# A change to a kernel

A Trainium2 kernel in Tile for eight cores. Each change is traced through the code before it is run; then its result is given, and at the end why.

## The inputs

From the reference program:

~~~python
D_MODEL = 1024
BATCH = 1
SEQ = 256
DEPTH = 2
D_MIX = D_MODEL
GLA_HEADS = 4
GLA_DV = D_MIX // 2 // GLA_HEADS
GLA_DK = GLA_DV // 2
GLA_RANK = 16
GLA_GATE_NORM = 16.0
HG_HEADS = 4
HG_DK = 128
HG_DV = D_MIX // 2 // HG_HEADS
CHUNK = 64
D_FF_DENSE = 2816
N_EXPERTS = 8
TOP_K = 2
D_FF_EXPERT = 3584
PLE_DIM = 256
EPS = 1e-6
HEAD_EPS = 1e-5
F_MIN = 1e-6
GLA_QK = GLA_HEADS * GLA_DK
GLA_V = GLA_HEADS * GLA_DV
HG_K = HG_HEADS * HG_DK
HG_V = HG_HEADS * HG_DV
IN_SPLIT_SIZES = (GLA_QK, GLA_QK, GLA_V, GLA_V, GLA_RANK, GLA_RANK,
                  HG_K, HG_K, HG_K, HG_V, HG_V)
D_IN_PROJ = sum(IN_SPLIT_SIZES)
kernel_name = "hybrid_gla_hgrn2_moe_bidir_encoder"
_drawn_inputs = setup_float32
def setup_float32(seed: int = 0) -> dict:
    key = jax.random.key(0)
    ks = jax.random.split(key, 24)
    f32 = jnp.float32
    def nrm(k, shape, fan_in):
        return jax.random.normal(k, shape, f32) * (fan_in ** -0.5)
    def gain(k, shape):
        return 1.0 + 0.05 * jax.random.normal(k, shape, f32)
    n_dense = (DEPTH + 1) // 2
    n_moe = DEPTH // 2
    return {
        "x": jax.random.normal(ks[0], (BATCH, SEQ, D_MODEL), f32),
        "p": jax.random.normal(ks[1], (DEPTH, BATCH, SEQ, PLE_DIM), f32),
        "w_in": nrm(ks[2], (DEPTH, D_MODEL, D_IN_PROJ), D_MODEL),
        "gla_wg2": nrm(ks[3], (DEPTH, 2, GLA_RANK, GLA_QK), GLA_RANK),
        "gla_bg": 0.1 * jax.random.normal(ks[4], (DEPTH, 2, GLA_QK), f32),
        "hg_lb_logits": jax.random.normal(ks[5], (DEPTH, 2, HG_K), f32),
        "gla_onorm": gain(ks[6], (DEPTH, GLA_DV)),
        "hg_onorm": gain(ks[7], (DEPTH, HG_DV)),
        "w_out": nrm(ks[8], (DEPTH, D_MIX, D_MODEL), D_MIX),
        "norm_mix": gain(ks[9], (DEPTH, D_MODEL)),
        "norm_ffn": gain(ks[10], (DEPTH, D_MODEL)),
        "w_dense_gate": nrm(ks[11], (n_dense, D_MODEL, D_FF_DENSE), D_MODEL),
        "w_dense_up": nrm(ks[12], (n_dense, D_MODEL, D_FF_DENSE), D_MODEL),
        "w_dense_down": nrm(ks[13], (n_dense, D_FF_DENSE, D_MODEL), D_FF_DENSE),
        "w_router": nrm(ks[14], (n_moe, D_MODEL, N_EXPERTS), D_MODEL),
        "w_exp_gate": nrm(ks[15], (n_moe, N_EXPERTS, D_MODEL, D_FF_EXPERT), D_MODEL),
        "w_exp_up": nrm(ks[16], (n_moe, N_EXPERTS, D_MODEL, D_FF_EXPERT), D_MODEL),
        "w_exp_down": nrm(ks[17], (n_moe, N_EXPERTS, D_FF_EXPERT, D_MODEL), D_FF_EXPERT),
        "w_ple_proj": nrm(ks[18], (DEPTH, PLE_DIM, D_MODEL), PLE_DIM),
        "w_ple_gate": nrm(ks[19], (DEPTH, D_MODEL, D_MODEL), D_MODEL),
        "norm_ple": gain(ks[20], (DEPTH, D_MODEL)),
        "norm_final": gain(ks[21], (D_MODEL,)),
    }
def setup_float32(seed=0):
    import zlib
    import numpy as np
    out = dict(_drawn_inputs(seed))
    spreads = {}
    factors = {}
    for name, (base, spread) in spreads.items():
        noise = np.random.default_rng([zlib.crc32(name.encode()), seed]).standard_normal(out[name].shape)
        drawn = base * np.exp(spread * noise) if base else spread * noise
        out[name] = __import__('jax').numpy.asarray(drawn.astype(out[name].dtype))
    for name, factor in factors.items():
        out[name] = (out[name] * factor).astype(out[name].dtype)
    return out
def setup_inputs():
    return {k: jnp.asarray(v).astype(jnp.bfloat16) for k, v in setup_float32(0).items()}
~~~

## The kernel

This version passes the check below. Parts that the changes do not touch are left out, as marked.

~~~python
import numpy as np
import concourse.bass as bass
from concourse import mybir
BF = mybir.dt.bfloat16
F32 = mybir.dt.float32
AF = mybir.ActivationFunctionType
ALU = mybir.AluOpType
EX = ("core_a", "core_b", "hbm")
GROUPS = [list(range(8))]
D = 1024
HALVES = (64, 32, 16, 8, 4)
def input_shard_spec():
    return {
        "w_dense_gate": (None, None, EX),
        "w_dense_up": (None, None, EX),
        "w_dense_down": (None, EX, None),
        "w_exp_gate": (None, EX, None, None),
        "w_exp_up": (None, EX, None, None),
        "w_exp_down": (None, EX, None, None),
    }
def _decay_consts():
    T = 256
    s = np.arange(T)[:, None]
    t = np.arange(T)[None, :]
    def level(h):
        a = (t // (2 * h)) * 2 * h
        up = t >= a + h
        return np.where(up, (s >= a + h) & (s <= t), (s > t) & (s <= a + h - 1)).astype(np.float32)
    def pair(h):
        return ((s // (2 * h) == t // (2 * h)) & (s % (2 * h) < h) & (t % (2 * h) >= h)).astype(np.float32)
    r = (t // 4) * 4 + 1
    diag = ((s > r) & (s <= t)).astype(np.float32) - ((s > t) & (s <= r)).astype(np.float32)
    lv = [level(h) for h in HALVES]
    m = [pair(h) for h in HALVES] + [((s // 4 == t // 4) & (s <= t)).astype(np.float32)]
    cross = level(128)
    out = []
    for d in range(2):
        f = (lambda a: a) if d == 0 else (lambda a: a[::-1, ::-1])
        lo = lambda a: f(a)[:128, :128]
        hi = lambda a: f(a)[128:, 128:]
        cols = [lo(-diag), lo(cross)] + [lo(a) for a in lv] + [lo(diag)]
        cols += [lo(-diag), hi(cross), lo(lv[0]), lo(lv[1])]
        cols += [lo(a) for a in m[:4]]
        for j in range(2):
            cols += [np.full((128, 128), float(j != d), np.float32), lo(m[4]), lo(m[5])]
        on = np.ones((128, 128), np.float32)
        on[:, 0] = d == 0
        on[:, 1] = d == 1
        cols += [on]
        out.append(np.concatenate(cols, axis=1))
    return np.stack(out)
def kernel(tc, ins, outs):
# ... lines 53 to 56 left out
    NPL = 23
    CAP = 96
# ... lines 59 to 61 left out
    iotc = nc.inline_tensor(np.tile(np.arange(256, dtype=np.float32), (128, 1)), name="iota_const")
# ... lines 63 to 73 left out
    ):
        nc.scalar.preload_act_table_set("natural_log_exp_and_others")
        jobs = []
        def dma(out, in_):
            jobs.append((out, in_))
        def issue(n=None, after=None):
            for i in range(len(jobs) if n is None else n):
                o, a = jobs.pop(0)
                d = nc.sync.dma_start(out=o, in_=a)
                if i == 0 and after is not None:
                    tc.add_manual_dep(
                        d.ins, after.ins.name, mybir.DependencyInfo(mybir.DependencyClass.Sync, mybir.DependencyReason.DATA), reason="loads beside the exchange"
                    )
        sdma = nc.scalar.dma_start
        def yone():
            return pp.tile([128, 512], F32, name="y", tag="y", bufs=2)
        def one():
            return pp.tile([128, 512], F32, name="b", tag="b", bufs=6)
        recv_o = [keep.tile([128, 8, 3, 32], BF, name=f"recv_o{l}") for l in range(2)]
        recv_v = [keep.tile([128, 8, 8, 32], BF, name="recv_v")] * 2
        recv_p = [keep.tile([128, 8, 8, 32], BF, name="recv_p")] * 2
        recv_u = keep.tile([128, 8, 8, 32], BF, name="recv_u")
        recv_f = recv_u[:].rearrange("p k r t -> p k (r t)")
        xt = wk.tile([128, 2, 1024], BF, name="xt", tag="t4a")
        nc.sync.dma_start(out=xt[:, 0, :], in_=ins["x"][0, 0:128, :])
        sdma(out=xt[:, 1, :], in_=ins["x"][0, 128:256, :])
        def load_win(l):
            w = wp.tile([128, 8, 784], BF, name="win", tag="win")
            src = ins["w_in"][l].rearrange("(k p) c -> p k c", p=128)
            segs = [
                (0, 16, 1536 + dirn * 16),
                (144, 128, 2080 + head * 128 + dirn * 512),
                (16, 64, 256 + head * 64),
                (80, 64, head * 64),
                (272, 128, 1568 + head * 128),
                (656, 128, 1024 + head * 128 + dirn * 2592),
                (400, 128, 512 + head * 128),
                (528, 128, 3104 + head * 128),
            ]
            g2 = wp.tile([128, 64], BF, name="wg2", tag="wg2")
            for i, (o, n, c) in enumerate(segs):
                dma(out=w[:, :, o : o + n], in_=src[:, :, bass.ds(c, n)])
                if i == 1:
                    dma(out=g2[0:16, :], in_=ins["gla_wg2"][l, bass.ds(dirn, 1), :, bass.ds(head * 64, 64)].rearrange("o r c -> (o r) c"))
                    dma(out=g2[16:17, :], in_=ins["gla_bg"][l, bass.ds(dirn, 1), bass.ds(head * 64, 64)])
            return w, g2
        def load_square(name, l, tag):
            w = wp.tile([128, 8, 1024], BF, name=tag, tag=tag)
            src = ins[name][l].rearrange("(k p) c -> p k c", p=128)
            for i in range(4):
                dma(out=w[:, 2 * i : 2 * i + 2, :], in_=src[:, 2 * i : 2 * i + 2, :])
            return w
        def load_ple(l):
            pj = wp.tile([128, 2, 1024], BF, name="wplp", tag="wplp")
            dma(out=pj[:], in_=ins["w_ple_proj"][l].rearrange("(k p) c -> p k c", p=128))
            return load_square("w_ple_gate", l, "wple"), pj
        idn = keep.tile([128, 128], BF, name="idn")
        sdma(out=idn[:], in_=eye[:, :])
        rows = keep.tile([128, 128], BF, name="rows")
        wide = keep.tile([128, 512], BF, name="wide")
# ... lines 134 to 146 left out
        dc = keep.tile([128, NPL, 128], BF, name="dc")
        dma(out=dc[:], in_=dcon[bass.ds(dirn, 1)].rearrange("o s (a t) -> (o s) a t", t=128))
        xown = wk.tile([32, 1024], BF, name="xown", tag="hid")
        dma(out=xown[:], in_=ins["x"][0, bass.ds(pid * 32, 32), :])
        pown = wk.tile([32, 2, 256], BF, name="pown", tag="st")
        dma(out=pown[:], in_=ins["p"][:, 0, bass.ds(pid * 32, 32), :].rearrange("l t c -> t l c"))
        lbrows = keep.tile([1, 2, 128], BF, name="lbrows")
        lbcols = keep.tile([2, 128], BF, name="lbcols")
        lsrc = ins["hg_lb_logits"][:, bass.ds(dirn, 1), bass.ds(head * 128, 128)]
        dma(out=lbcols[:], in_=lsrc.rearrange("l o c -> (l o) c"))
        dma(out=lbrows[:], in_=lsrc.rearrange("l o c -> o l c"))
        sel = keep.tile([128, 8], F32, name="sel")
        dma(out=sel[:], in_=selc[bass.ds(pid, 1)].rearrange("o p e -> (o p) e"))
        wr = keep.tile([128, 8, 8], BF, name="wr")
        dma(out=wr[:], in_=ins["w_router"][0].rearrange("(k p) e -> p k e", p=128))
        tri = keep.tile([128, 128], BF, name="tri")
        dma(out=tri[:], in_=tric[:, :])
        iot = keep.tile([128, 256], F32, name="iot")
        dma(out=iot[:], in_=iotc[:, :])
        wout0 = load_square("w_out", 0, "wout")
        wdg = wp.tile([128, 8, 352], BF, name="wdg")
        dma(out=wdg[:], in_=ins["w_dense_gate"][0].rearrange("(k p) f -> p k f", p=128))
        wdu = wp.tile([128, 8, 352], BF, name="wdu")
        dma(out=wdu[:], in_=ins["w_dense_up"][0].rearrange("(k p) f -> p k f", p=128))
        wdd = wp.tile([128, 3, 1024], BF, name="wdd")
        dma(out=wdd[:, 0:2, :], in_=ins["w_dense_down"][0, 0:256, :].rearrange("(k p) c -> p k c", p=128))
        dma(out=wdd[0:96, 2, :], in_=ins["w_dense_down"][0, 256:352, :])
        issue()
        ones = keep.tile([128, 128], BF, name="ones")
        nc.vector.memset(ones[:], 1.0)
        onesd = keep.tile([128, 128], BF, name="onesd")
        nc.vector.memset(onesd[:], 1.0 / 1024)
        onesv = keep.tile([128, 128], BF, name="onesv")
        nc.vector.memset(onesv[:], 1.0 / 128)
        epsD = keep.tile([128, 1], F32, name="epsD")
        nc.vector.memset(epsD[:], 1e-6)
        epsH = keep.tile([128, 1], F32, name="epsH")
        nc.vector.memset(epsH[:], 1e-5)
        vecs = keep.tile([128, 128], F32, name="vecs")
        mixw = keep.tile([128, 16], F32, name="mixw")
        def warm(n):
            p = one()
            for i in range(n):
                nc.tensor.matmul(p[:], onesd[:], wide[:], start=True, stop=True)
        nmix = lambda l, k: mixw[:, 8 * l + k : 8 * l + k + 1]
        nffn = lambda l: vecs[:, 16 + 8 * l : 24 + 8 * l]
        nple = lambda l: vecs[:, 32 + 8 * l : 40 + 8 * l]
        nfin = vecs[:, 48:56]
        def rstd_of(ps, eps, dst, scale=1.0):
            nc.scalar.activation(dst, ps, AF.Ln, bias=eps, scale=scale)
            nc.scalar.activation(dst, dst, AF.Exp, scale=-0.5)
        ss = wk.tile([128, 2], F32, name="ss")
        junk = wk.tile([128, 1024], BF, name="junk", tag="t2a")
        junk2 = wk.tile([128, 1024], BF, name="junk2", tag="t4c")
        warm(26)
# ... lines 202 to 205 left out
        rs = wk.tile([128, 2], F32, name="rs")
        rstd_of(ss[:], epsD[:], rs[:], scale=1.0 / 1024)
        nc.vector.tensor_copy(mixw[:], pt[:, 0:16])
        xs = wk.tile([128, 2, 1024], BF, name="xs", tag="t4c")
        for j in range(2):
            nc.vector.tensor_scalar(xs[:, j, :], xt[:, j, :], rs[:, j : j + 1], None, ALU.mult)
        uT = wk.tile([128, 8, 256], BF, name="uT", tag="t4b")
# ... lines 213 to 220 left out
        hres = keep.tile([128, 8, 32], F32, name="hres")
        hf = hres[:].rearrange("p k t -> p (k t)")
        pT = keep.tile([128, 2, 2, 32], BF, name="pT")
        lbc = keep.tile([128, 4], F32, name="lbc")
        lbt = keep.tile([128, 4, 128], F32, name="lbt")
        def own_tokens():
            pt = one()
            for k in range(8):
                nc.tensor.matmul(pt[:, 32 * k : 32 * k + 32], xown[:, 128 * k : 128 * k + 128], idn[0:32, 0:32], start=True, stop=True)
            nc.vector.tensor_copy(hf, pt[:, 0:256])
            pt = one()
            for l in range(2):
                for k in range(2):
                    c = 32 * (2 * l + k)
                    nc.tensor.matmul(pt[:, c : c + 32], pown[:, l, 128 * k : 128 * k + 128], idn[0:32, 0:32], start=True, stop=True)
            nc.scalar.copy(pT[:].rearrange("p a b t -> p (a b t)"), pt[:, 0:128])
        def lower_bounds():
            pt = one()
            nc.tensor.matmul(pt[:, 0:2], lbcols[:], idn[0:2, 0:2], start=True, stop=True)
            nc.vector.tensor_copy(lbc[:, 2:4], pt[:, 0:2])
            nc.vector.tensor_tensor(lbc[:, 0:1], lbc[:, 2:3], lbc[:, 3:4], ALU.subtract)
            nc.vector.tensor_scalar(lbc[:, 0:1], lbc[:, 0:1], 40.0, -40.0, ALU.min, ALU.max)
            nc.scalar.activation(lbc[:, 1:2], lbc[:, 0:1], AF.Exp)
            nc.vector.tensor_scalar(lbc[:, 2:3], lbc[:, 1:2], 1.0, None, ALU.add)
            nc.vector.reciprocal(lbc[:, 2:3], lbc[:, 2:3])
            nc.vector.tensor_tensor(lbc[:, 3:4], lbc[:, 1:2], lbc[:, 2:3], ALU.mult)
            pt = one()
            nc.tensor.matmul(pt[:, 0:256], ones[0:1, :], lbrows[:].rearrange("p a b -> p (a b)"), start=True, stop=True)
            nc.vector.tensor_copy(lbt[:, 0:2, :].rearrange("p a b -> p (a b)"), pt[:, 0:256])
            nc.vector.tensor_tensor(lbt[:, 0, :], lbt[:, 0, :], lbt[:, 1, :], ALU.subtract)
            nc.vector.tensor_scalar(lbt[:, 0, :], lbt[:, 0, :], 40.0, -40.0, ALU.min, ALU.max)
            nc.scalar.activation(lbt[:, 1, :], lbt[:, 0, :], AF.Exp)
            nc.vector.tensor_scalar(lbt[:, 2, :], lbt[:, 1, :], 1.0, None, ALU.add)
            nc.vector.reciprocal(lbt[:, 2, :], lbt[:, 2, :])
            nc.vector.tensor_tensor(lbt[:, 3, :], lbt[:, 1, :], lbt[:, 2, :], ALU.mult)
        def local_norm(wvec, dst):
            sq = wk2.tile([128, 8, 32], BF, name="sq")
            nc.vector.tensor_tensor(sq[:], hres[:], hres[:], ALU.mult)
            p = one()
            for k in range(8):
                nc.tensor.matmul(p[:, 0:32], onesd[:], sq[:, k, :], start=k == 0, stop=k == 7)
            rr = wk2.tile([128, 32], F32, name="rr")
            rstd_of(p[:, 0:32], epsD[:], rr[:])
            hw = wk2.tile([128, 8, 32], F32, name="hw")
            nc.gpsimd.tensor_tensor(hw[:], hres[:], wvec.unsqueeze(2).to_broadcast([128, 8, 32]), ALU.mult)
            return nc.vector.tensor_tensor(dst, hw[:], rr[:].unsqueeze(1).to_broadcast([128, 8, 32]), ALU.mult)
        def mixer(l, u, win, g2, wout):
            mm = nc.tensor.matmul
            as3 = lambda a: a.rearrange("p (s t) -> p s t", t=32)
            send = wk2.tile([128, 8, 3, 32], BF, name="send")
# ... lines 271 to 277 left out
            glr = wk2.tile([32, 256], BF, name="glr")
# ... lines 279 to 289 left out
            gm = wk2.tile([128, 3, 128], F32, name="gm")
# ... lines 291 to 294 left out
            gg = wk2.tile([128, 2, 64], BF, name="gg")
            nc.vector.tensor_tensor(gg[:].rearrange("p a b -> p (a b)"), gm[:, 0, :], gm[:, 2, :], ALU.subtract)
            zz = [wk.tile([128, 1024], F32, name=n, tag=n) for n in ("z", "e", "sg")]
            z, e, sg = zz
            gh = wk2.tile([128, 2, 128], BF, name="gh")
# ... lines 300 to 306 left out
            else:
                nc.scalar.activation(sg[:, t4], sg[:, t4], AF.Exp, scale=-1.0)
                s3 = sg[:, t4].rearrange("p (a b) -> p a b", a=2)
                nc.vector.tensor_tensor(s3, s3, lbt[:, 3:4, :].to_broadcast([128, 2, 128]), ALU.mult)
                nc.vector.tensor_tensor(s3, s3, lbt[:, 2:3, :].to_broadcast([128, 2, 128]), ALU.add)
                nc.vector.tensor_scalar(sg[:, t4], sg[:, t4], 1e-6, None, ALU.max)
                nc.scalar.activation(ghf, sg[:, t4], AF.Ln)
            gkq = wk2.tile([128, 3, 128], BF, name="gkq")
            nc.vector.tensor_copy(gkq[:, 0:2, :].rearrange("p a b -> p (a b)"), pk[:, 0:256])
            nc.scalar.activation(gkq[:, 2, :], pk[:, 256:384], AF.Copy, scale=0.125)
            pf = one()
            for o, c0 in ((0, 144), (256, 272)):
                for k in range(8):
                    mm(pf[:, o : o + 256], win[:, k, c0 : c0 + 128], u(k), start=k == 0, stop=k == 7)
            hq = wk2.tile([128, 256], BF, name="hq")
            hk = wk2.tile([128, 256], BF, name="hk")
# ... lines 323 to 330 left out
            def exps(pes, lw, j, n, pos):
                mm(pes[0], lw, dc[:, 0:4, :] if j == 0 else dc[:, 8:12, :], start=True, stop=True, **pos)
                mm(pes[1], lw, dc[:, 4:8, :], start=True, stop=True, **pos)
            pe = [yone(), yone()]
            for j in range(2):
                exps([p[64 * j : 64 * j + 64, :] for p in pe], gg[:, j, :], j, 64, dict(tile_position=(0, 64 * j)))
            for j in range(2):
                mm(pk[64 * j : 64 * j + 64, 384:512], gg[:, 1 - j, :], dc[:, 9 if j == 0 else 1, :], start=True, stop=True, tile_position=(0, 64 * j))
            ee = wk2.tile([128, 8, 128], BF, name="ee", bufs=3)
            for i in range(2):
                nc.scalar.activation(ee[:, 4 * i : 4 * i + 4, :].rearrange("p a b -> p (a b)"), pe[i][:], AF.Exp, scale=1.0 / 16)
            ex = wk2.tile([128, 128], BF, name="ex")
            nc.scalar.activation(ex[:], pk[:, 384:512], AF.Exp, scale=1.0 / 16)
            ehg = []
            for j in range(2):
                pe = [yone(), yone()] if j else [one(), one()]
                exps([p[:] for p in pe], gh[:, j, :], j, 128, {})
                eh = wk2.tile([128, 8, 128], BF, name="ee", bufs=3)
# ... lines 349 to 351 left out
            qt = wk2.tile([128, 1, 7, 128], BF, name="qt")
            kt = wk2.tile([128, 1, 7, 128], BF, name="kt")
            kx = wk2.tile([128, 128], BF, name="kx")
            b7 = [128, 7, 128]
            nc.vector.tensor_tensor(qt[:, 0], ee[:, 1:8, :], gkq[:, 2:3, :].to_broadcast(b7), ALU.mult)
            nc.vector.tensor_tensor(kt[:, 0], ee[:, 0:7, :], gkq[:, 0:1, :].to_broadcast(b7), ALU.mult)
            nc.gpsimd.tensor_tensor(kx[:], ex[:], gkq[:, 1, :], ALU.mult)
            pv = one()
            for j in range(2):
                for k in range(8):
                    mm(pv[:, 256 * j : 256 * j + 256], u(k, j), win[:, k, 400:656], start=k == 0, stop=k == 7)
            vv = wk2.tile([128, 2, 256], BF, name="vv")
            nc.scalar.copy(vv[:].rearrange("p a b -> p (a b)"), pv[:])
            pr = one()
            for k in range(8):
                mm(pr[:, 0:256], win[:, k, 656:784], u(k), start=k == 0, stop=k == 7)
            qt2 = wk2.tile([128, 2, 7, 128], BF, name="qt2")
            kt2 = wk2.tile([128, 2, 7, 128], BF, name="kt2")
            def planes(j):
                sl = slice(128 * j, 128 * j + 128)
                nc.vector.tensor_tensor(qt2[:, j], ehg[j][:, 1:8, :], hq[:, sl].unsqueeze(1).to_broadcast(b7), ALU.mult)
                nc.vector.tensor_tensor(kt2[:, j], ehg[j][:, 0:7, :], hk[:, sl].unsqueeze(1).to_broadcast(b7), ALU.mult)
            pl = [(2, 1), (3, 2), (4, 3), (5, 4), (6, 5), (0, 6)]
            def scores(kx_, kk, qq, sm, j):
                p1 = one()
                p2 = one()
                mm(p2[:, 0:128], kx_, qq(0), start=True, stop=True)
                for i in range(2):
                    mm(p2[:, 128 + 128 * i : 256 + 128 * i], kk(pl[4 + i][0]), qq(pl[4 + i][1]), start=True, stop=True)
                for i in range(4):
                    mm(p1[:, 128 * i : 128 * i + 128], kk(pl[i][0]), qq(pl[i][1]), start=True, stop=True)
                raw = wk2.tile([128, 3, 128], BF, name="raw", bufs=2)
                nc.scalar.copy(raw[:].rearrange("p a b -> p (a b)"), p2[:, 0:384])
                nc.gpsimd.tensor_tensor(sm[:, j, 4:7, :], raw[:], dc[:, 16 + 3 * j : 19 + 3 * j, :], ALU.mult)
                nc.vector.tensor_tensor(sm[:, j, 0:4, :], p1[:].rearrange("p (a b) -> p a b", b=128), dc[:, 12:16, :], ALU.mult)
                return p2
            def attend(kind, p2, sm, j):
                vo = 128 * kind
                o = p2[:, 384:512]
                for i in range(7):
                    mm(o, vv[:, 1 - j if i == 4 else j, vo : vo + 128], sm[:, j, i, :], start=i == 0, stop=i == 6)
                return nc.scalar.copy(send[:, 4 * j : 4 * j + 4, kind, :], as3(o))
            sm = [wk2.tile([128, 2, 7, 128], BF, name=f"sm{i}", tag=f"sm{i}") for i in range(2)]
# ... lines 395 to 397 left out
            pg = [sg0(0), sg0(1)]
            planes(0)
            planes(1)
            nc.vector.tensor_scalar(z[:, t1], pr[:, 0:256], -44.0, None, ALU.max)
# ... lines 402 to 404 left out
            if l == 0:
                head_gains()
# ... lines 407 to 419 left out
            o = wk2.tile([128, 4, 2, 32], F32, name="osum")
            arrived["o%d" % l] = nc.vector.tensor_tensor(o[:], rv[:, :, 0, 0:2, :], rv[:, :, 1, 0:2, :], ALU.add)
            osq = wk2.tile([128, 256], BF, name="osq")
# ... lines 423 to 426 left out
            rr = wk2.tile([128, 256], F32, name="rr2")
# ... lines 428 to 430 left out
            y = wk2.tile([128, 4, 2, 32], BF, name="y")
# ... lines 432 to 437 left out
        def ple(l, w, pj):
            u3 = wk2.tile([128, 8, 32], BF, name="u3")
            pr = one()
            mm = nc.tensor.matmul
            for m in range(8):
                for c in range(2):
                    mm(pr[:, 32 * m : 32 * m + 32], pj[:, c, 128 * m : 128 * m + 128], pT[:, l, c, :], start=c == 0, stop=c == 1)
            prs = wk2.tile([128, 256], F32, name="prs", tag="osum")
            nc.scalar.activation(prs[:], pr[:, 0:256], AF.Copy, scale=0.5)
            local_norm(nple(l), u3[:])
            nc.scalar.preload_act_table_set("silu_and_others")
            pg = one()
            for m in range(8):
                for c in range(8):
                    mm(pg[:, 32 * m : 32 * m + 32], w[:, c, 128 * m : 128 * m + 128], u3[:, c, :], start=c == 0, stop=c == 7)
            gz = wk2.tile([128, 256], F32, name="gz")
            nc.scalar.activation(gz[:], pg[:, 0:256], AF.Tanh, scale=0.5)
            nc.scalar.preload_act_table_set("natural_log_exp_and_others")
            nc.vector.scalar_tensor_tensor(gz[:], gz[:], 1.0, prs[:], ALU.add, ALU.mult)
            nc.vector.tensor_tensor(hf, hf, gz[:], ALU.add)
        arrived = {}
        def gather(dst, src, name, pat="R p f -> S p R f", between=None):
            cc.remote_dma_broadcast_einops(dst, src, remote_sem=sem[name], repeat=pat)
            if between:
                between()
            cc.wait_inc(sem[name], 16, acquire=[dst])
        def glu(dst, pg, n, parts):
            eg = wk2.tile([128, 256], F32, name="eg", bufs=2)
            P = slice(0, parts)
            nc.scalar.activation(eg[P, 0:n], pg[P, 0, :], AF.Silu)
            return nc.vector.tensor_tensor(dst, eg[P, 0:n], pg[P, 1, :], ALU.mult)
        def fold_partials(l, part, between=None):
            cc.remote_dma_broadcast_einops(recv_p[l][:].rearrange("p r a b -> p r (a b)"), part, remote_sem=sem["p%d" % l], rearrange="R p S f -> S p R f")
            if between:
                between()
            cc.wait_inc(sem["p%d" % l], 16, acquire=[recv_p[l][:]])
            p = one()
            for r in range(8):
                arrived["p%d" % l] = nc.tensor.matmul(p[:, 0:256], idn[:], recv_p[l][:, r].rearrange("p a b -> p (a b)"), start=r == 0, stop=r == 7)
            nc.vector.tensor_tensor(hf, hf, p[:, 0:256], ALU.add)
        wrow = [keep.tile([128, 1], F32, name=f"wrow{l}") for l in range(2)]
        fwdcol = keep.tile([128, 1], F32, name="fwdcol")[:]
        bwdcol = keep.tile([128, 1], F32, name="bwdcol")[:]
        def head_gains():
            pt = one()
            nc.tensor.matmul(pt[:, 0:128], rows[:], idn[:], start=True, stop=True)
            nc.vector.tensor_copy(vecs[:], pt[:, 0:128])
            nc.vector.tensor_copy(fwdcol, dc[:, 22, 0:1])
            nc.vector.tensor_copy(bwdcol, dc[:, 22, 1:2])
            for l in range(2):
                nc.vector.tensor_tensor(wrow[l][:], vecs[:, 56 + l : 57 + l], fwdcol, ALU.mult)
                nc.vector.scalar_tensor_tensor(wrow[l][:], vecs[:, 58 + l : 59 + l], bwdcol, wrow[l][:], ALU.mult, ALU.add)
        names = ["o0", "v0", "p0", "u", "o1", "v1", "p1", "f"]
        shared = [recv_o[0][:], recv_o[1][:], recv_v[0][:], recv_p[0][:], recv_u[:]]
        with tc.manual_schedule(engines={mybir.EngineType.SP, mybir.EngineType.Activation}), tc.collective(replica_groups=GROUPS, shared_outs=shared, sems=8) as cc:
# ... lines 493 to 499 left out
            def load_unit(fp, tag=None):
                if tag == "dense":
                    t = [wp.tile([128, 2048], BF, name="u" + x, tag=x)[:] for x in ("wdg", "wdu", "wdd")]
                elif tag:
                    whole = wp.tile([128, 3, 2048], BF, name="unit", tag=tag)
                    t = [whole[:, i, :] for i in range(3)]
                else:
                    t = [ep.tile([128, 2048], BF, name="ue", tag=x)[:] for x in ("ug", "uu", "ud")]
                eg_ = t[0].rearrange("p (k c) -> p k c", c=256)
                eu_ = t[1].rearrange("p (k c) -> p k c", c=256)
                ed_ = t[2].rearrange("p (k c) -> p k c", c=1024)
                dma(out=eg_, in_=wge[:, :, 256 * fp : 256 * fp + 256])
                dma(out=eu_, in_=wue[:, :, 256 * fp : 256 * fp + 256])
                dma(out=ed_, in_=wde[:, 2 * fp : 2 * fp + 2, :])
                return eg_, eu_, ed_
            def after_send(l, sent):
                if l == 0:
                    ple0.extend(load_ple(0))
                    issue(4, sent)
                    own_tokens()
                else:
                    units.extend([load_unit(4, "wple"), load_unit(5, "win")])
                    issue(4, sent)
# ... lines 523 to 525 left out
            v = wk2.tile([128, 8, 32], BF, name="v")
# ... lines 527 to 529 left out
            def beside_v0():
                issue(None, vi)
                warm(8)
            gather(rall(recv_v[0]), flat(v[:]), "v0", between=beside_v0)
            hid = wk.tile([128, 3, 256], BF, name="hid", tag="hid")
# ... lines 535 to 541 left out
            part = wk.tile([128, 8, 8, 32], BF, name="part", tag="t4c")
# ... lines 543 to 558 left out
            def beside_p0():
                issue(6, pi)
                warm(9)
                lower_bounds()
            fold_partials(0, rall(part), beside_p0)
            ple(0, *ple0)
            u1 = wk2.tile([128, 8, 32], BF, name="u1")
            ui = local_norm(vecs[:, 8:16], u1[:])
            units.extend([load_unit(1), load_unit(2), load_unit(3, "dense")])
            def beside_u():
                issue(None, ui)
                warm(8)
            gather(recv_u[:], u1[:], "u", "R p k t -> S p k R t", between=beside_u)
            mixer(1, lambda k, j=None: flat2(recv_u[:, k]) if j is None else flat2(recv_u[:, k])[:, 128 * j : 128 * j + 128], *win1, wout1)
            v = wk2.tile([128, 8, 32], BF, name="v")
# ... lines 574 to 577 left out
            def beside_v1():
                issue(None, vi)
                warm(8)
# ... lines 581 to 586 left out
            ple1 = load_ple(1)
            units.append(load_unit(13))
            late = jobs[3:5]
            del jobs[3:5]
            jobs.extend(late)
            issue()
            lg = wk.tile([128, 2, 8], F32, name="lg")
            nc.vector.tensor_copy(lg[:].rearrange("p a b -> p (a b)"), prt[:, 0:16])
            vtok = wk.tile([128, 2, 1024], BF, name="vtok", tag="t4a")
# ... lines 596 to 601 left out
            mx = wk.tile([128, 2, 8], F32, name="mx")
            sc = wk.tile([128, 5, 2], F32, name="sc")
            ex = wk.tile([128, 2, 2, 8], F32, name="ex")
# ... lines 605 to 615 left out
            mbf = wk.tile([128, 2], BF, name="mbf")
# ... lines 617 to 623 left out
            pos = wk.tile([128, 4], F32, name="pos")
            nc.vector.tensor_copy(pos[:, 0:3], ppos[:, 0:3])
            cnt = wk.tile([128, 1], mybir.dt.int32, name="cnt")
# ... lines 627 to 633 left out
            part = wk.tile([128, 8, 8, 32], BF, name="part", tag="t4c")
            def expert_pass(i0, n, get_unit):
                mm = nc.tensor.matmul
                st = wk.tile([128, 2, n], BF, name="st", tag="st")
                sgt = wk.tile([128, 2, n], BF, name="sgt", tag="sgt")
                for j in range(2):
                    nc.vector.tensor_scalar(st[:, j, :], iot[:, i0 : i0 + n], pos[:, j : j + 1], mown[:, j : j + 1], ALU.is_equal, ALU.mult)
                vg = wk.tile([128, 8, n], BF, name="vg", tag="t2a")
# ... lines 642 to 652 left out
                gt = wk.tile([128, 256], BF, name="gt")
                nc.scalar.copy(gt[0:n, :], pg[0:n, 0:256])
                hes = [wk2.tile([128, 2, 128], BF, name=f"he{i}", tag=f"he{i}") for i in range(2)]
# ... lines 656 to 658 left out
                yp = [yone(), yone()]
                def down(fp, he, ed_):
                    for f in range(2):
                        for q in range(2):
                            mm(yp[q][:], he[:, f, :], ed_[:, f, 512 * q : 512 * q + 512], start=fp == 0 and f == 0, stop=fp == 13 and f == 1)
                late = None
                for fp in range(14):
                    eg_, eu_, ed_ = get_unit(fp)
                    pgu = one()[:, 0 : 4 * n].rearrange("p (a b) -> p a b", a=2)
# ... lines 668 to 672 left out
                    eg = wk2.tile([128, 256], F32, name="eg", bufs=2)
# ... lines 674 to 679 left out
                ys = wk.tile([128, 1024], BF, name="ys", tag="t4b")
# ... lines 681 to 695 left out
            def reload(fp):
                u = load_unit(fp)
                issue()
                return u
            expert_pass(0, CAP, lambda fp: units[fp])
            many = nc.values_load(cnt[0:1, 0:1], min_val=0, max_val=256)
# ... lines 702 to 705 left out
            fold_partials(1, rall(part), lambda: warm(9))
            ple(1, *ple1)
            fin = wk2.tile([128, 8, 32], BF, name="fin")
# ... lines 709 to 713 left out
            fo = wk2.tile([128, 256], BF, name="fo")
# ... lines 715 to 719 left out
~~~

## The check

Each version is built for the chip and then run in the instruction-level simulator with its race detector on. The run must end, and the outputs must be finite and agree with the reference within bounds. A version can fail by a data race, a semaphore race, a deadlock, NaN or inf, wrong values, a read of memory that it has not written, or a refusal by the build. The simulator fills memory that was never written with NaN and refuses most reads of bytes that still belong to an earlier tile. Tile gives a tile its slot at its first write; tiles of one tag take their slots in the order in which the code first writes them, while other ready work may be reordered; a deadlock over slots is found when the kernel is built.

## Change 1, to the kernel above

~~~diff
--- before.py
+++ after.py
@@ -38,11 +38,8 @@
         f = (lambda a: a) if d == 0 else (lambda a: a[::-1, ::-1])
         lo = lambda a: f(a)[:128, :128]
         hi = lambda a: f(a)[128:, 128:]
-        cols = [lo(-diag), lo(cross)] + [lo(a) for a in lv] + [lo(diag)]
-        cols += [lo(-diag), hi(cross), lo(lv[0]), lo(lv[1])]
-        cols += [lo(a) for a in m[:4]]
-        for j in range(2):
-            cols += [np.full((128, 128), float(j != d), np.float32), lo(m[4]), lo(m[5])]
+        cols = [hi(cross), lo(-diag), lo(cross)] + [lo(a) for a in lv] + [lo(diag)]
+        cols += [lo(a) for a in m]
         on = np.ones((128, 128), np.float32)
         on[:, 0] = d == 0
         on[:, 1] = d == 1
@@ -54,7 +51,7 @@
     nc = tc.nc
     out = outs[0]
     bf = ml_dtypes.bfloat16
-    NPL = 23
+    NPL = 16
     CAP = 96
     dcon = nc.inline_tensor(_decay_consts().astype(bf), name="decay_consts")
     eye = nc.inline_tensor(np.eye(128, dtype=np.float32).astype(bf), name="eye_const")
@@ -76,14 +73,21 @@
         jobs = []
         def dma(out, in_):
             jobs.append((out, in_))
-        def issue(n=None, after=None):
-            for i in range(len(jobs) if n is None else n):
+        def cost(ap):
+            n = 1
+            for d in ap.shape:
+                n *= d
+            return n * 2 / 330e3 * (2 if ap.shape[-1] * 2 < 512 else 1)
+        def issue(budget=1e9, after=None):
+            while jobs and budget > 0.4:
                 o, a = jobs.pop(0)
+                budget -= cost(o)
                 d = nc.sync.dma_start(out=o, in_=a)
-                if i == 0 and after is not None:
+                if after is not None:
                     tc.add_manual_dep(
                         d.ins, after.ins.name, mybir.DependencyInfo(mybir.DependencyClass.Sync, mybir.DependencyReason.DATA), reason="loads beside the exchange"
                     )
+                    after = None
         sdma = nc.scalar.dma_start
         def yone():
             return pp.tile([128, 512], F32, name="y", tag="y", bufs=2)
@@ -120,8 +124,8 @@
         def load_square(name, l, tag):
             w = wp.tile([128, 8, 1024], BF, name=tag, tag=tag)
             src = ins[name][l].rearrange("(k p) c -> p k c", p=128)
-            for i in range(4):
-                dma(out=w[:, 2 * i : 2 * i + 2, :], in_=src[:, 2 * i : 2 * i + 2, :])
+            for i in range(8):
+                dma(out=w[:, i, :], in_=src[:, i, :])
             return w
         def load_ple(l):
             pj = wp.tile([128, 2, 1024], BF, name="wplp", tag="wplp")
@@ -198,7 +202,7 @@
         ss = wk.tile([128, 2], F32, name="ss")
         junk = wk.tile([128, 1024], BF, name="junk", tag="t2a")
         junk2 = wk.tile([128, 1024], BF, name="junk2", tag="t4c")
-        warm(26)
+        warm(13)
         pt = one()
         nc.tensor.matmul(pt[:, 0:16], rows[0:16, :], idn[0:16, 0:16], start=True, stop=True)
         nc.scalar.activation(junk[:], xt[:, 0, :], AF.Square, accum_out=ss[:, 0:1])
@@ -306,6 +310,7 @@
                 nc.vector.tensor_scalar(ghf, sg[:, t4], -1.0, float(np.log(1e-6)), ALU.mult, ALU.max)
             else:
                 nc.scalar.activation(sg[:, t4], sg[:, t4], AF.Exp, scale=-1.0)
+            def forget_tail():
                 s3 = sg[:, t4].rearrange("p (a b) -> p a b", a=2)
                 nc.vector.tensor_tensor(s3, s3, lbt[:, 3:4, :].to_broadcast([128, 2, 128]), ALU.mult)
                 nc.vector.tensor_tensor(s3, s3, lbt[:, 2:3, :].to_broadcast([128, 2, 128]), ALU.add)
@@ -314,10 +319,37 @@
             gkq = wk2.tile([128, 3, 128], BF, name="gkq")
             nc.vector.tensor_copy(gkq[:, 0:2, :].rearrange("p a b -> p (a b)"), pk[:, 0:256])
             nc.scalar.activation(gkq[:, 2, :], pk[:, 256:384], AF.Copy, scale=0.125)
+            def exps(pes, lw, j, pos):
+                if j == 0:
+                    mm(pes[0], lw, dc[:, 1:5, :], start=True, stop=True, **pos)
+                else:
+                    mm(pes[0][:, 0:128], lw, dc[:, 1, :], start=True, stop=True, **pos)
+                    mm(pes[0][:, 128:256], lw, dc[:, 0, :], start=True, stop=True, **pos)
+                    mm(pes[0][:, 256:512], lw, dc[:, 3:5, :], start=True, stop=True, **pos)
+                mm(pes[1], lw, dc[:, 5:9, :], start=True, stop=True, **pos)
+            pe = [yone(), yone()]
+            for j in range(2):
+                exps([p[64 * j : 64 * j + 64, :] for p in pe], gg[:, j, :], j, dict(tile_position=(0, 64 * j)))
+            for j in range(2):
+                mm(pk[64 * j : 64 * j + 64, 384:512], gg[:, 1 - j, :], dc[:, 0 if j == 0 else 2, :], start=True, stop=True, tile_position=(0, 64 * j))
+            ee = wk2.tile([128, 8, 128], BF, name="ee", bufs=3)
+            for i in range(2):
+                nc.scalar.activation(ee[:, 4 * i : 4 * i + 4, :].rearrange("p a b -> p (a b)"), pe[i][:], AF.Exp, scale=1.0 / 16)
+            ex = wk2.tile([128, 128], BF, name="ex")
+            nc.scalar.activation(ex[:], pk[:, 384:512], AF.Exp, scale=1.0 / 16)
+            qt = wk2.tile([128, 1, 7, 128], BF, name="qt")
+            kt = wk2.tile([128, 1, 7, 128], BF, name="kt")
+            kx = wk2.tile([128, 128], BF, name="kx")
+            b7 = [128, 7, 128]
+            nc.vector.tensor_tensor(qt[:, 0], ee[:, 1:8, :], gkq[:, 2:3, :].to_broadcast(b7), ALU.mult)
+            nc.vector.tensor_tensor(kt[:, 0], ee[:, 0:7, :], gkq[:, 0:1, :].to_broadcast(b7), ALU.mult)
+            nc.gpsimd.tensor_tensor(kx[:], ex[:], gkq[:, 1, :], ALU.mult)
             pf = one()
             for o, c0 in ((0, 144), (256, 272)):
                 for k in range(8):
                     mm(pf[:, o : o + 256], win[:, k, c0 : c0 + 128], u(k), start=k == 0, stop=k == 7)
+            if l:
+                forget_tail()
             hq = wk2.tile([128, 256], BF, name="hq")
             hk = wk2.tile([128, 256], BF, name="hk")
             t2 = slice(0, 512)
@@ -328,43 +360,14 @@
             omlb = 1.0 if l == 0 else lbc[:, 3:4]
             nc.vector.scalar_tensor_tensor(hk[:], e[:, 0:256], omlb, sg[:, 0:256], ALU.mult, ALU.mult)
             nc.vector.scalar_tensor_tensor(hq[:], z[:, 256:512], 128.0**-0.5, sg[:, 256:512], ALU.mult, ALU.mult)
-            def exps(pes, lw, j, n, pos):
-                mm(pes[0], lw, dc[:, 0:4, :] if j == 0 else dc[:, 8:12, :], start=True, stop=True, **pos)
-                mm(pes[1], lw, dc[:, 4:8, :], start=True, stop=True, **pos)
-            pe = [yone(), yone()]
-            for j in range(2):
-                exps([p[64 * j : 64 * j + 64, :] for p in pe], gg[:, j, :], j, 64, dict(tile_position=(0, 64 * j)))
-            for j in range(2):
-                mm(pk[64 * j : 64 * j + 64, 384:512], gg[:, 1 - j, :], dc[:, 9 if j == 0 else 1, :], start=True, stop=True, tile_position=(0, 64 * j))
-            ee = wk2.tile([128, 8, 128], BF, name="ee", bufs=3)
-            for i in range(2):
-                nc.scalar.activation(ee[:, 4 * i : 4 * i + 4, :].rearrange("p a b -> p (a b)"), pe[i][:], AF.Exp, scale=1.0 / 16)
-            ex = wk2.tile([128, 128], BF, name="ex")
-            nc.scalar.activation(ex[:], pk[:, 384:512], AF.Exp, scale=1.0 / 16)
             ehg = []
             for j in range(2):
                 pe = [yone(), yone()] if j else [one(), one()]
-                exps([p[:] for p in pe], gh[:, j, :], j, 128, {})
+                exps([p[:] for p in pe], gh[:, j, :], j, {})
                 eh = wk2.tile([128, 8, 128], BF, name="ee", bufs=3)
                 for i in range(2):
                     nc.scalar.activation(eh[:, 4 * i : 4 * i + 4, :].rearrange("p a b -> p (a b)"), pe[i][:], AF.Exp)
                 ehg.append(eh)
-            qt = wk2.tile([128, 1, 7, 128], BF, name="qt")
-            kt = wk2.tile([128, 1, 7, 128], BF, name="kt")
-            kx = wk2.tile([128, 128], BF, name="kx")
-            b7 = [128, 7, 128]
-            nc.vector.tensor_tensor(qt[:, 0], ee[:, 1:8, :], gkq[:, 2:3, :].to_broadcast(b7), ALU.mult)
-            nc.vector.tensor_tensor(kt[:, 0], ee[:, 0:7, :], gkq[:, 0:1, :].to_broadcast(b7), ALU.mult)
-            nc.gpsimd.tensor_tensor(kx[:], ex[:], gkq[:, 1, :], ALU.mult)
-            pv = one()
-            for j in range(2):
-                for k in range(8):
-                    mm(pv[:, 256 * j : 256 * j + 256], u(k, j), win[:, k, 400:656], start=k == 0, stop=k == 7)
-            vv = wk2.tile([128, 2, 256], BF, name="vv")
-            nc.scalar.copy(vv[:].rearrange("p a b -> p (a b)"), pv[:])
-            pr = one()
-            for k in range(8):
-                mm(pr[:, 0:256], win[:, k, 656:784], u(k), start=k == 0, stop=k == 7)
             qt2 = wk2.tile([128, 2, 7, 128], BF, name="qt2")
             kt2 = wk2.tile([128, 2, 7, 128], BF, name="kt2")
             def planes(j):
@@ -380,10 +383,11 @@
                     mm(p2[:, 128 + 128 * i : 256 + 128 * i], kk(pl[4 + i][0]), qq(pl[4 + i][1]), start=True, stop=True)
                 for i in range(4):
                     mm(p1[:, 128 * i : 128 * i + 128], kk(pl[i][0]), qq(pl[i][1]), start=True, stop=True)
-                raw = wk2.tile([128, 3, 128], BF, name="raw", bufs=2)
-                nc.scalar.copy(raw[:].rearrange("p a b -> p (a b)"), p2[:, 0:384])
-                nc.gpsimd.tensor_tensor(sm[:, j, 4:7, :], raw[:], dc[:, 16 + 3 * j : 19 + 3 * j, :], ALU.mult)
-                nc.vector.tensor_tensor(sm[:, j, 0:4, :], p1[:].rearrange("p (a b) -> p a b", b=128), dc[:, 12:16, :], ALU.mult)
+                raw = wk2.tile([128, 2, 128], BF, name="raw", bufs=2)
+                nc.scalar.copy(raw[:].rearrange("p a b -> p (a b)"), p2[:, 128:384])
+                nc.gpsimd.tensor_tensor(sm[:, j, 5:7, :], raw[:], dc[:, 13:15, :], ALU.mult)
+                nc.scalar.activation(sm[:, j, 4, :], p2[:, 0:128], AF.Copy, scale=fwdcol if j else bwdcol)
+                nc.vector.tensor_tensor(sm[:, j, 0:4, :], p1[:].rearrange("p (a b) -> p a b", b=128), dc[:, 9:13, :], ALU.mult)
                 return p2
             def attend(kind, p2, sm, j):
                 vo = 128 * kind
@@ -395,15 +399,24 @@
             sg0 = lambda j: scores(kx[64 * j : 64 * j + 64, :], lambda i: kt[64 * j : 64 * j + 64, 0, i, :], lambda i: qt[64 * j : 64 * j + 64, 0, i, :], sm[0], j)
             sh0 = lambda j: scores(kt2[:, 1 - j, 1, :], lambda i: kt2[:, j, i, :], lambda i: qt2[:, j, i, :], sm[1], j)
             t1 = slice(512, 768)
+            if l == 0:
+                head_gains()
             pg = [sg0(0), sg0(1)]
             planes(0)
             planes(1)
+            pv = one()
+            for j in range(2):
+                for k in range(8):
+                    mm(pv[:, 256 * j : 256 * j + 256], u(k, j), win[:, k, 400:656], start=k == 0, stop=k == 7)
+            vv = wk2.tile([128, 2, 256], BF, name="vv")
+            nc.scalar.copy(vv[:].rearrange("p a b -> p (a b)"), pv[:])
+            pr = one()
+            for k in range(8):
+                mm(pr[:, 0:256], win[:, k, 656:784], u(k), start=k == 0, stop=k == 7)
             nc.vector.tensor_scalar(z[:, t1], pr[:, 0:256], -44.0, None, ALU.max)
             nc.scalar.activation(e[:, t1], z[:, t1], AF.Exp, scale=-1.0)
             nc.scalar.activation(sg[:, t1], e[:, t1], AF.Ln, bias=1.0)
             nc.scalar.activation(sg[:, t1], sg[:, t1], AF.Exp, scale=-1.0)
-            if l == 0:
-                head_gains()
             ph0 = sh0(0)
             attend(0, pg[0], sm[0], 0)
             attend(0, pg[1], sm[0], 1)
@@ -435,23 +448,36 @@
                 for c in range(8):
                     mm(pm[:, 32 * m : 32 * m + 32], wout[:, c, 128 * m : 128 * m + 128], y[:, c % 4, c // 4, :], start=c == 0, stop=c == 7)
             nc.vector.tensor_tensor(hf, hf, pm[:, 0:256], ALU.add)
-        def ple(l, w, pj):
-            u3 = wk2.tile([128, 8, 32], BF, name="u3")
+        def ple_proj(l, pj):
             pr = one()
-            mm = nc.tensor.matmul
             for m in range(8):
                 for c in range(2):
-                    mm(pr[:, 32 * m : 32 * m + 32], pj[:, c, 128 * m : 128 * m + 128], pT[:, l, c, :], start=c == 0, stop=c == 1)
+                    nc.tensor.matmul(pr[:, 32 * m : 32 * m + 32], pj[:, c, 128 * m : 128 * m + 128], pT[:, l, c, :], start=c == 0, stop=c == 1)
             prs = wk2.tile([128, 256], F32, name="prs", tag="osum")
             nc.scalar.activation(prs[:], pr[:, 0:256], AF.Copy, scale=0.5)
-            local_norm(nple(l), u3[:])
-            nc.scalar.preload_act_table_set("silu_and_others")
+            return prs
+        def ple(l, w, prs):
+            mm = nc.tensor.matmul
+            u3 = wk2.tile([128, 8, 32], BF, name="u3")
+            nc.vector.tensor_tensor(u3[:], hres[:], nple(l).unsqueeze(2).to_broadcast([128, 8, 32]), ALU.mult)
+            sq = wk2.tile([128, 8, 32], BF, name="sq")
+            nc.scalar.activation(sq[:], hres[:], AF.Square)
+            ps = one()
             pg = one()
+            rr = wk2.tile([128, 32], F32, name="rr")
             for m in range(8):
                 for c in range(8):
                     mm(pg[:, 32 * m : 32 * m + 32], w[:, c, 128 * m : 128 * m + 128], u3[:, c, :], start=c == 0, stop=c == 7)
+                if m == 2:
+                    for k in range(8):
+                        mm(ps[:, 0:32], onesd[:], sq[:, k, :], start=k == 0, stop=k == 7)
+            rstd_of(ps[:, 0:32], epsD[:], rr[:])
+            nc.scalar.preload_act_table_set("silu_and_others")
             gz = wk2.tile([128, 256], F32, name="gz")
-            nc.scalar.activation(gz[:], pg[:, 0:256], AF.Tanh, scale=0.5)
+            nc.vector.tensor_tensor(
+                gz[:].rearrange("p (m t) -> p m t", t=32), pg[:, 0:256].rearrange("p (m t) -> p m t", t=32), rr[:].unsqueeze(1).to_broadcast([128, 8, 32]), ALU.mult
+            )
+            nc.scalar.activation(gz[:], gz[:], AF.Tanh, scale=0.5)
             nc.scalar.preload_act_table_set("natural_log_exp_and_others")
             nc.vector.scalar_tensor_tensor(gz[:], gz[:], 1.0, prs[:], ALU.add, ALU.mult)
             nc.vector.tensor_tensor(hf, hf, gz[:], ALU.add)
@@ -482,8 +508,8 @@
             pt = one()
             nc.tensor.matmul(pt[:, 0:128], rows[:], idn[:], start=True, stop=True)
             nc.vector.tensor_copy(vecs[:], pt[:, 0:128])
-            nc.vector.tensor_copy(fwdcol, dc[:, 22, 0:1])
-            nc.vector.tensor_copy(bwdcol, dc[:, 22, 1:2])
+            nc.vector.tensor_copy(fwdcol, dc[:, 15, 0:1])
+            nc.vector.tensor_copy(bwdcol, dc[:, 15, 1:2])
             for l in range(2):
                 nc.vector.tensor_tensor(wrow[l][:], vecs[:, 56 + l : 57 + l], fwdcol, ALU.mult)
                 nc.vector.scalar_tensor_tensor(wrow[l][:], vecs[:, 58 + l : 59 + l], bwdcol, wrow[l][:], ALU.mult, ALU.add)
@@ -508,18 +534,20 @@
                 eg_ = t[0].rearrange("p (k c) -> p k c", c=256)
                 eu_ = t[1].rearrange("p (k c) -> p k c", c=256)
                 ed_ = t[2].rearrange("p (k c) -> p k c", c=1024)
-                dma(out=eg_, in_=wge[:, :, 256 * fp : 256 * fp + 256])
-                dma(out=eu_, in_=wue[:, :, 256 * fp : 256 * fp + 256])
-                dma(out=ed_, in_=wde[:, 2 * fp : 2 * fp + 2, :])
+                for t_, w_ in ((eg_, wge), (eu_, wue)):
+                    for h in range(2):
+                        dma(out=t_[:, 4 * h : 4 * h + 4, :], in_=w_[:, 4 * h : 4 * h + 4, 256 * fp : 256 * fp + 256])
+                for h in range(2):
+                    dma(out=ed_[:, h, :], in_=wde[:, 2 * fp + h, :])
                 return eg_, eu_, ed_
             def after_send(l, sent):
                 if l == 0:
                     ple0.extend(load_ple(0))
-                    issue(4, sent)
+                    issue(7.9, sent)
                     own_tokens()
                 else:
-                    units.extend([load_unit(4, "wple"), load_unit(5, "win")])
-                    issue(4, sent)
+                    units.append(load_unit(5, "win"))
+                    issue(7.4, sent)
             ple0 = []
             units = []
             mixer(0, lambda k, j=None: uT[:, k, :] if j is None else uT[:, k, 128 * j : 128 * j + 128], *win0, wout0)
@@ -528,8 +556,9 @@
             nc.scalar.preload_act_table_set("silu_and_others")
             win1 = load_win(1)
             def beside_v0():
-                issue(None, vi)
+                issue(11.2, vi)
                 warm(8)
+                lower_bounds()
             gather(rall(recv_v[0]), flat(v[:]), "v0", between=beside_v0)
             hid = wk.tile([128, 3, 256], BF, name="hid", tag="hid")
             for f in range(3):
@@ -557,16 +586,17 @@
             wout1 = load_square("w_out", 1, "wout")
             units.append(load_unit(0))
             def beside_p0():
-                issue(6, pi)
-                warm(9)
-                lower_bounds()
+                issue(9.6, pi)
+                prs.append(ple_proj(0, ple0[1]))
+                warm(5)
+            prs = []
             fold_partials(0, rall(part), beside_p0)
-            ple(0, *ple0)
+            ple(0, ple0[0], prs[0])
             u1 = wk2.tile([128, 8, 32], BF, name="u1")
             ui = local_norm(vecs[:, 8:16], u1[:])
-            units.extend([load_unit(1), load_unit(2), load_unit(3, "dense")])
+            units.extend([load_unit(1), load_unit(2), load_unit(3, "dense"), load_unit(4, "wple")])
             def beside_u():
-                issue(None, ui)
+                issue(16.5, ui)
                 warm(8)
             gather(recv_u[:], u1[:], "u", "R p k t -> S p k R t", between=beside_u)
             mixer(1, lambda k, j=None: flat2(recv_u[:, k]) if j is None else flat2(recv_u[:, k])[:, 128 * j : 128 * j + 128], *win1, wout1)
@@ -576,7 +606,7 @@
             for fp in range(7, 13):
                 units.append(load_unit(fp, {10: "dense", 11: "win", 12: "wout"}.get(fp)))
             def beside_v1():
-                issue(None, vi)
+                issue(after=vi)
                 warm(8)
             gather(recv_v[1][:], v[:], "v1", "R p k t -> S p k R t", between=beside_v1)
             vT = lambda k, j: flat2(recv_v[1][:, k])[:, 128 * j : 128 * j + 128]
@@ -584,12 +614,9 @@
             for j in range(2):
                 for k in range(8):
                     nc.tensor.matmul(prt[:, 8 * j : 8 * j + 8], vT(k, j), wr[:, k, :], start=k == 0, stop=k == 7)
+            units.append(load_unit(13))
             ple1 = load_ple(1)
-            units.append(load_unit(13))
-            late = jobs[3:5]
-            del jobs[3:5]
-            jobs.extend(late)
-            issue()
+            issue(4.77 + 7)
             lg = wk.tile([128, 2, 8], F32, name="lg")
             nc.vector.tensor_copy(lg[:].rearrange("p a b -> p (a b)"), prt[:, 0:16])
             vtok = wk.tile([128, 2, 1024], BF, name="vtok", tag="t4a")
@@ -664,6 +691,10 @@
                 late = None
                 for fp in range(14):
                     eg_, eu_, ed_ = get_unit(fp)
+                    if i0 == 0 and fp == 13:
+                        down(*late)
+                        late = None
+                        warm(16)
                     pgu = one()[:, 0 : 4 * n].rearrange("p (a b) -> p a b", a=2)
                     for i, w in enumerate((eg_, eu_)):
                         for f in range(2):
@@ -694,17 +725,24 @@
                     else:
                         nc.scalar.copy(dstp, srcp)
             def reload(fp):
+                kept = jobs[:]
+                del jobs[:]
                 u = load_unit(fp)
                 issue()
+                jobs.extend(kept)
                 return u
+            many = nc.values_load(cnt[0:1, 0:1], min_val=0, max_val=256)
             expert_pass(0, CAP, lambda fp: units[fp])
-            many = nc.values_load(cnt[0:1, 0:1], min_val=0, max_val=256)
             with tc.If(many > CAP):
                 expert_pass(CAP, 128, reload)
                 expert_pass(CAP + 128, 128 - CAP, reload)
             nc.scalar.preload_act_table_set("natural_log_exp_and_others")
-            fold_partials(1, rall(part), lambda: warm(9))
-            ple(1, *ple1)
+            prs = []
+            def beside_p1():
+                issue()
+                prs.append(ple_proj(1, ple1[1]))
+            fold_partials(1, rall(part), beside_p1)
+            ple(1, ple1[0], prs[0])
             fin = wk2.tile([128, 8, 32], BF, name="fin")
             local_norm(nfin, fin[:])
             pf = one()
~~~

### Trace

1. Hunks in order.
- `_decay_consts`: 16 planes instead of 23, with `NPL = 16`.
- `issue`: takes a time budget through `cost`; the `after` dependency goes on the first load only.
- `load_square`: 8 jobs. `warm(13)`.
- Mixer: `forget_tail` is deferred; the `exps` calls for GLA, `qt`, `kt` and `kx` move before `pf`; `pv` and `pr` move after `planes`; plane 4 of `sm` is written by ScalarE with `fwdcol` or `bwdcol`; `head_gains` moves earlier.
- `ple`: split into `ple_proj` and a norm applied after the matmul.
- Units: 6 jobs each, unit 4 queued earlier, new budgets, unit 13 before `load_ple(1)`.
- `lower_bounds` moves to `beside_v0`.
- `expert_pass`: early `down` and `warm(16)` at fp 13. `reload` keeps queued jobs. `values_load` moves ahead of the first pass.

2. Do the new plane numbers select the old matrices? New planes: 0 hi(cross), 1 -diag, 2 lo(cross), 3..7 the five levels, 8 diag, 9..14 `m`, 15 `on`; 3+5+1+6+1 = 16.
- Old `dc[:, 0:4]` was -diag, lo(cross), lv0, lv1; new `dc[:, 1:5]` is the same.
- Old 8:12 was -diag, hi(cross), lv0, lv1; the new j = 1 uses 1, 0, 3:5.
- Old 4:8 becomes 5:9.
- The cross product used 9 or 1 and now uses 0 or 2.
- Masks 12:16 become 9:13; m4 and m5 are 13:15.
All match, and `dc[:, 15, 0:1]` is the old `dc[:, 22, 0:1]`.

3. Do three `start=True` matmuls in one bank lose anything? They write columns 0:128, 128:256 and 256:512, each complete in itself. The Trainium skill's PSUM page says that `first_mm` clears bits over the bank and quadrants, not data, and nothing accumulates here. All 512 columns are written before the Exp.

4. Is plane 4 of `sm` right? The old factor was float(j != d): j = 0 gives 0 for d = 0 and 1 for d = 1, which is `on[:, 1]`, or `bwdcol`. For j = 1 it is `fwdcol`. The expression `fwdcol if j else bwdcol` agrees. The scale is a [128,1] F32 SBUF operand with a PSUM input and SBUF output, legal for ScalarE. Its first reader follows `head_gains()` in the l == 0 branch, which writes both columns. The raw copy now covers p2 128:384, matching planes 5:7.

5. Is gh ready? For l = 1 `forget_tail()` runs before `exps(..., gh[:, j, :], ...)`. For l = 0 ghf is written in the first branch. Is `vv` defined before use? `attend` is first called after the moved `nc.scalar.copy(vv...)`. `z[:, t1]` follows the moved `pr`.

6. Can the six `b` slots deadlock? Layer 0 order: pk, pf, two pe, pt, p1a, p2a, p1b, p2b, pv, pr, p1c, p2c. ScalarE is manually ordered, and p2c's raw copy precedes the attend copies that free p2a and p2b. At p2c's first write the long-lived tiles are p2a and p2b; even with pv, pr and p1c, five are held. pk, pf, pe, pt, p1a and p1b have readers earlier than that on ScalarE and VectorE. Slots come from a free pool, so a sixth exists; only a fixed rotation would tie p2c to p2a. No cycle. The `y` pairs keep their order, as do the three `ee` tiles.

7. Does any budget leave a load unissued before its reader? A 1024-column plane costs 128·1024·2/330e3 = 0.794; a unit is 6 such, 4.77.
- `after_send(0)`: 1.589 + 8·0.794. Budget 7.9 stands at about 0.75 before the eighth square, above 0.4, so all nine go.
- `beside_v0`: win1 costs 784·0.01241 = 9.73 plus small rows; under 11.2, all go.
- `beside_p0`: 14 jobs, 9.6 lets 12 go: all of wout1 and 4 of unit 0.
- `beside_u`: 2 + 24 = 26 jobs, 16.5 lets 21 go; 5 of unit 4 remain.
- `after_send(1)`: 5 + 6 = 11, 7.4 lets 9 go; 2 remain.
- `beside_v1`: unlimited, so units through 12 are complete.
- `issue(4.77 + 7)`: unit 13 leaves 7.0, pj leaves 5.41, seven squares go; one square remains.
- `beside_p1` issues that one before `ple(1, ...)`.
Every reader follows its write. `reload` sets the remaining square aside and puts it back, so nothing of `ple1` falls inside the `If`.

8. Do unit indices and tags hold? 0; then 1, 2, 3, 4; then 5 in `after_send(1)`; 7 to 12 are visible; 13 last. Unit 6 is in left-out lines, as before. The `wple` tag goes ple0, unit 4, ple1, and unit 4's first job comes after `ple(0, ...)` in the code. `win` goes win1, 5, 11. On SP, unit 10 waits for unit 3 (if `dense` has one buffer); nothing that unit 3's consumers need lies behind it.

9. Does the earlier `values_load` make a cycle with SP? `cnt` is computed before it. SP may sit at a unit load that waits on the first expert pass. The other engines' loads need only `cnt`, if each engine loads its own register; the call's internals are not printed, so a joint rendezvous cannot be excluded. `many` is read only at the `If`.

10. `ple`: u3 is hres·w in bf16, pg is the product, then gz = pg·rr with rr per token, constant over partitions since `onesd` sums them. The algebra commutes. The norm matmuls go to `ps`, another bank, after the m = 2 group closes. The multiply has one PSUM input. `prs` in tag `osum` is written after the mixer's use and no other `osum` comes between. pj and pT are both written before `ple_proj`.

11. `lbcols` and `lbrows` came in an `issue()` before the mixer; `lbt` and `lbc` are first needed in layer 1. Its Exp runs after `preload_act_table_set("silu_and_others")`. Is that garbage? The ScalarE page says that a function missing from the set gives wrong results, but that a compiler pass puts a load before each activation needing one. That costs time only.

12. fp 13: `down(*late)` for fp 12, then `late = None`, then `warm(16)` into a `b` tile. The `yp` sums are in `y` banks, so they are untouched, and fp 12 still precedes fp 13's stop. The later test of `late` is left out; `late = None` also enters at fp 0, so some guard exists, though its form is unseen.

13. Weighing: no fault was found. The riskiest new access is the queued loads against their readers, closed by `issue(after=vi)` and `issue()` in `beside_p1`. Residual doubt lies in the moved `values_load`, the slot order around p2c and the unseen `late` guard. The forecast is a pass.

Verdict before the run: it passes the check (chance of passing: 77 in 100).

### Result

The version passed the check.

## Why change 1 passed

A near version read memory that it had not written, or went out of bounds:

~~~text
concourse.bass_interp.WorkerFailure: Worker process crashed during simulation: 1 (exit code 1), 2 (exit code 1), 3 (exit code 1), 4 (exit code 1), 5 (exit code 1), 6 (exit code 1), 8 (exit code 1)
Worker 1 raised RuntimeError: Attempt to read data for sbuf tensor wple_1526 (id: 173) accessed memory that's potentially conflicting with
- wple_569 (line 125, id: 79)
(The other workers' errors are in this exception's `raised`, and on stderr.)
~~~

From that version to this one:

~~~diff
--- before.py
+++ after.py
@@ -726,6 +726,9 @@
                         nc.scalar.copy(dstp, srcp)
             def reload(fp):
+                kept = jobs[:]
+                del jobs[:]
                 u = load_unit(fp)
                 issue()
+                jobs.extend(kept)
                 return u
             many = nc.values_load(cnt[0:1, 0:1], min_val=0, max_val=256)
~~~

The easiest place to break is the last `w_ple_gate` plane of layer 1. `issue(4.77 + 7)` issues unit 13 (six loads of 0.794), `pj` (1.589) and seven planes; the balance is then about -0.15, so plane 7 stays in `jobs`. `reload` is traced inside `with tc.If(many > CAP):`, and its `issue()` has no budget.

Without `kept = jobs[:]`, `del jobs[:]` and `jobs.extend(kept)`, that `issue()` puts plane 7's load inside the arm. The list is then empty when `beside_p1` runs, and a core that skips the arm never loads the plane. `ple(1, ...)` still reads it at `c` = 7.

The message fits. Line 125 is the `wp.tile` in `load_square`, by the hunk header of the diff, and a unit's tile in this tag is named `unit`; so `wple_569` is layer 0's tile and `wple_1526` layer 1's. Unit 4, between them in the tag, covers 3 x 2048 = 6144 elements per partition, while plane 7 is elements 7168 to 8191, so layer 0's bytes remain there. Worker 7 is not listed; it likely took the arm.

The rule is from the code: a load popped from a Python list during tracing runs only if the arm that holds it runs. The refusal of an earlier tile's bytes is the checker's. On a chip the near version would likely use stale weights there; not run.

The trace in hindsight. Step 7 decided it: its counts (9, 12, 21, 9 loads issued, one plane left) recount correctly, and "`reload` sets the remaining square aside and puts it back" is the protection. Step 13 names only `issue(after=vi)` and `issue()` in `beside_p1`; the second works only because of `kept`.

Step 6 is false in "p1a, p2a, p1b, p2b": `scores` writes `p2` first, so each p2 precedes its p1. Hence "even with pv, pr and p1c, five are held" is also wrong: p1c is not yet written at p2c's first write, so p2a, p2b, pv and pr make four.

Step 6's free pool is how slots are given. Step 9's `values_load` and step 12's guard on `late` rested on guesses or left-out lines. The pass settles that these raise no fault in the checker.

To carry over. When loads wait in a Python list and a helper traced inside a runtime `If` drains that list, check that only the arm's own loads are popped there. Count what each budget leaves in the list and find where each leftover is issued for a reader after the join.
